# A change to a kernel

A Trainium2 kernel in raw Bass. Each change is traced through the code before it is run; then its result is given, and at the end why.

## The inputs

From the reference program:

~~~python
D_MODEL = 1024
BATCH = 1
SEQ = 512
DEPTH = 1
SSM_WIDTH = D_MODEL // 2
SSM_GROUP = 16
SSM_GROUPS = SSM_WIDTH // SSM_GROUP
SSM_STATE = 64
NSA_HEADS = 8
NSA_KV_GROUPS = 2
HEADS_PER_GROUP = NSA_HEADS // NSA_KV_GROUPS
HEAD_DIM = 64
NSA_WIDTH = NSA_HEADS * HEAD_DIM
CMP_STRIDE = 16
CMP_BLOCK = 2 * CMP_STRIDE
CMP_HIDDEN = 2 * HEAD_DIM
SEL_BLOCK = 64
SEL_TOP_K = 16
WINDOW = 512
Q_BLOCK = 128
D_FF = 4 * D_MODEL
N_MIXERS = 2
KV_WIDTH = 3 * 2 * NSA_KV_GROUPS * HEAD_DIM
IN_WIDTH = SSM_WIDTH + NSA_WIDTH + KV_WIDTH + 3 * NSA_HEADS + N_MIXERS * D_MODEL
EPS = 1e-6
NEG_INF = -1e30
FORCE_BONUS = 1e4
GRID_W = 64
CTX_LEN = 256
D_MIX = D_MODEL
ML_HEADS = 4
ML_HEAD_DIM = 128
ML_WIDTH = ML_HEADS * ML_HEAD_DIM
HG_HEADS = 4
HG_HEAD_DIM = 128
HG_WIDTH = HG_HEADS * HG_HEAD_DIM
ML_COLS = 4 * ML_WIDTH + 4 * ML_HEADS
HG_COLS = 5 * HG_WIDTH
IN_COLS = ML_COLS + HG_COLS
CONV_W = 3
D_FF_2 = 2816
ML_CHUNK = 64
HG_CHUNK = 32
N_MOD = 6
F32 = jnp.float32
def setup_inputs(seed=0):
    out = dict(first_inputs(seed))
    for name, value in second_inputs(seed + 1).items():
        if name != "x":
            out[name + "_2"] = value
    return out
def setup_inputs(seed=0):
    import zlib
    import numpy as np
    out = dict(_drawn_inputs(seed))
    spreads = {}
    factors = {'norm1_g': 6.871,
     'ssm_a_re': 200.0,
     'ssm_a_im': 67.976,
     'ssm_log_dt': 71.592,
     'ssm_b_re': 139.16,
     'ssm_b_im': 132.656,
     'ssm_c_re': 136.72,
     'ssm_c_im': 132.408,
     'ssm_b_glu': 62.05,
     'cmp_pe_k': 8.0,
     'cmp_pe_v': 2.999,
     'q_norm_g': 8.0,
     'k_norm_g': 8.0,
     'norm2_g': 3.147,
     'ctx_2': 5.391,
     'b_mod_2': 2.895,
     'norm1_w_2': 4.337,
     'mlstm_norm_w_2': 56.096,
     'hgrn_lb_logits_2': 24.356,
     'hgrn_norm_w_2': 4.666,
     'c_ctx_2': 4.317,
     'mlstm_conv_w_2': 5.318,
     'norm2_w_2': 8.0}
    for name, (base, spread) in spreads.items():
        noise = np.random.default_rng([zlib.crc32(name.encode()), seed]).standard_normal(out[name].shape)
        drawn = base * np.exp(spread * noise) if base else spread * noise
        out[name] = __import__('jax').numpy.asarray(drawn.astype(out[name].dtype))
    for name, factor in factors.items():
        out[name] = (out[name] * factor).astype(out[name].dtype)
    return out
~~~

## The kernel

This version passes the check below. Parts that the changes do not touch are left out, as marked.

~~~python
import concourse.bass as bass
from concourse import mybir
from contextlib import ExitStack
F32 = mybir.dt.float32
F32R = mybir.dt.float32r
U8 = mybir.dt.uint8
ACT = mybir.ActivationFunctionType
ALU = mybir.AluOpType
AX = mybir.AxisListType
ds = bass.ds
P = 128
T, C, D = 512, 256, 1024
S = C + T
TT, CT, DT = T // P, C // P, D // P
ST = CT + TT
EPS = 1e-6
GROUPS, GROUP, STATE = 32, 16, 64
STEP = P // GROUP
CHUNKS = T // STEP
UT = GROUPS * GROUP // P
# ... lines 21 to 28 left out
MH = 4
FF2 = 2816
F2T = FF2 // P
TAPS = 9
GRID_W, ROWS = 64, 8
NMOD = 6
VEC = {}
# ... lines 36 to 42 left out
    VEC[_name] = _at
    _at += _rows
VEC_COLS = _at
# ... lines 46 to 62 left out
T0, C0 = offsets(TILES), offsets(CHUNK_OF)
BANKS, SLOTS = 4, 2
# ... lines 65 to 79 left out
SEGS = (P + 1) * ST
SUMS = 2 * SEGS + 16
PRE_F, SUF_B, PRE_B, CTX_F = (2 * SEGS + k for k in (0, 4, 8, 10))
# ... lines 83 to 88 stand in the diff
        self.eng, self.sem, self.base, self.n = eng, sem, 0, 0
    def mark(self, ins):
        ins.then_inc(self.sem, 1)
        self.n += 1
        return self.base + self.n
    def wait(self, value):
        self.eng.wait_ge(self.sem, value)
    def __call__(self, ins):
        self.wait(self.mark(ins))
    def enter(self, i, steps):
        self.start, self.steps = self.base + self.n, steps
        self.base, self.n = self.start + i * steps, 0
    def leave(self, rounds):
        assert self.n == self.steps, f"{self.n} steps, not {self.steps}"
        self.base, self.n = self.start + rounds * self.steps, 0
def two_block_program(nc, a, out):
    ctx = ExitStack()
    with ctx:
        def sb(name, shape, dt=F32):
# ... lines 108 to 111 left out
        def sem(name):
            return ctx.enter_context(nc.semaphore(name))
# ... lines 114 to 124 left out
        vec = sb("vec", [P, VEC_COLS])
# ... lines 126 to 135 left out
        hT = sb("hT", [P, DT, T])
        ring = sb("ring", [P, SLOTS, DT * 2 * P])
# ... lines 138 to 145 left out
        arena = sb("arena", [P, ARENA])
        def area(at, *shape):
            n = 1
            for k in shape:
                n *= k
            v = arena[:, at:at + n]
            names = "abcd"[:len(shape)]
            if len(shape) > 1:
                v = v.rearrange(f"p ({' '.join(names)}) -> p {' '.join(names)}",
                                **{k: s for k, s in zip(names[1:], shape[1:])})
            return v
        K = 1024
# ... lines 158 to 226 left out
        ml_q = area(0, MH, T)
        hg_g = area(2 * K, MH, T)
        y_all = area(0, 2 * MH, T)
        ml_k = area(4 * K, MH, S)
# ... lines 231 to 237 left out
        hcT = area(at, DT, C)
# ... lines 239 to 252 left out
        at = W2 + CT * T + TT * T // 2 + 2 * TT * P
        y_tok = area(at, TT, P)
        squared = area(at + TT * P, TT, P)
        at = W2 + 6 * S
        assert W2 + 2 * SEGS + SUMS <= at and W2 + 4 * K + 2 * P <= at
        gcol = area(at, 2, ST, MH)
        floor = area(at + 2 * ST * MH, 2, TT, MH)
        amod = area(at + 2 * ST * MH + 2 * TT * MH, 3, DT)
        lb = area(at + 2 * ST * MH + 2 * TT * MH + 3 * DT, 3, 2, MH)
        at += 2 * ST * MH + 2 * TT * MH + 3 * DT + 6 * MH
# ... lines 263 to 275 stand in the diff
        gated = sq
        out_tok = area(0, TT, D)
# ... lines 278 to 285 stand in the diff
            if b < 0:
                return w[:, d, s, :]
            return w[:, d, s, b * P:] if d == 0 else w[:, d, s, 0:(b + 1) * P]
        banks = [ctx.enter_context(nc.psum_tensor(f"bank{i}", [P, T], F32)) for i in range(8)]
        acc = banks[:BANKS]
# ... lines 291 to 296 left out
        loaded = [sem(f"chunk_loaded{i}") for i in range(SLOTS)]
        chunk_used = sem("chunk_used")
        acc_full = sem("acc_full")
        acc_out = [sem(f"acc_out{i}") for i in range(BANKS)]
        dve_step, act_step, pool_step = sem("dve_step"), sem("act_step"), sem("pool_step")
        consts = sem("consts")
        params, x_in, w_small = sem("params"), sem("x_in"), sem("w_small")
        sq_ready, sq_used = sem("sq_ready"), sem("sq_used")
        rstd_ready, h_ready = sem("rstd_ready"), sem("h_ready")
        s5_exp, s5_angle, s5_sin, s5_small, s5_bbar, pows_ready = (
            sem(n) for n in ("s5_exp", "s5_angle", "s5_sin", "s5_small", "s5_bbar", "pows_ready"))
        ca_ready, rot_ready, decay_ready = (sem(n) for n in ("ca_ready", "rot_ready", "decay_ready"))
        u_out, u_in, toep_zero, toep_in = (sem(n) for n in ("u_out", "u_in", "toep_zero", "toep_in"))
        e_swapped, z_scanned, z_swapped, xprev_ready = (sem(n) for n in ("e_swapped", "z_scanned", "z_swapped", "xprev_ready"))
        y_out, y_in, y_sum, gelu_done, yssm_ready = (sem(n) for n in ("y_out", "y_in", "y_sum", "gelu_done", "yssm_ready"))
        silu_ready, mod_full, mod_out, mod_in, mod_flipped, mod_ready = (
            sem(n) for n in ("silu_ready", "mod_full", "mod_out", "mod_in", "mod_flipped", "mod_ready"))
        mod_stored = [sem(f"mod_stored{k}") for k in range(2)]
        kv_in, blocks_ready = sem("kv_in"), sem("blocks_ready")
        hid_full, hid_ready, kc_full, kc_sq, kc_mean, kc_ready, vc_full, vc_ready = (
            sem(n) for n in ("hid_full", "hid_ready", "kc_full", "kc_sq", "kc_mean", "kc_ready", "vc_full", "vc_ready"))
        qk_sq, qk_rstd, k_normed, k_dup = (sem(n) for n in ("qk_sq", "qk_rstd", "k_normed", "k_dup"))
        qn_ready, score_full, cscore_full, score_ready, prob_ready, cprob_ready = (
            sem(n) for n in ("qn_ready", "score_full", "cscore_full", "score_ready", "prob_ready", "cprob_ready"))
        pt_full, pt_out, cpt_out, o_full, o_ready = (sem(n) for n in ("pt_full", "pt_out", "cpt_out", "o_full", "o_ready"))
        merged_ready, x1_ready, act_hi_ready, act_ready = (
            sem(n) for n in ("merged_ready", "x1_ready", "act_hi_ready", "act_ready"))
        h_new_ready, h_hi_ready = sem("h_new_ready"), sem("h_hi_ready")
        hi_ready, split_ready, split_used = sem("hi_ready"), sem("split_ready"), sem("split_used")
        stored = sem("stored")
        ctx_in, h_scaled = sem("ctx_in"), sem("h_scaled")
        g16_ready, rows_in, neg_ready, ln_ready, rows_ready, max_out, cols_ready = (
            sem(n) for n in ("g16_ready", "rows_in", "neg_ready", "ln_ready", "rows_ready", "max_out", "cols_ready"))
        lb_logit, lb_sig, lb_ready, same_ready, ones_ready = (
            sem(n) for n in ("lb_logit", "lb_sig", "lb_ready", "same_ready", "ones_ready"))
        z_ctx, z_ready, f_ready, logf_ready, sums_ready, sums_kept = (
            sem(n) for n in ("z_ctx", "z_ready", "f_ready", "logf_ready", "sums_ready", "sums_kept"))
        diff_ready, exp_ready, kq_ready, hg_o, hg_rstd, hg_y, hg_flipped, hg_done = (
            sem(n) for n in ("diff_ready", "exp_ready", "kq_ready", "hg_o", "hg_rstd", "hg_y", "hg_flipped", "hg_done"))
        max_in, qk_conv, qk_ready, gap_ready, w_ready, p_ready, p_masked, ml_o, ml_h, ml_rstd, ml_y = (
            sem(n) for n in ("max_in", "qk_conv", "qk_ready", "gap_ready", "w_ready", "p_ready", "p_masked", "ml_o",
# ... lines 338 to 343 stand in the diff
            return vrows[VEC[name] - at:VEC[name] - at + n, tile, 0:src.shape[1]], src
        def of128(ap):
# ... lines 346 to 349 left out
        param_loads += [rows(0, "hgrn_lb_logits_2", a["hgrn_lb_logits_2"].rearrange("d l (r c) -> (d l r) c", c=P)),
                        rows(VEC0, "mlstm_conv_w_2", a["mlstm_conv_w_2"][0].rearrange("y x (r c) -> (y x r) c", c=P), 1),
# ... lines 352 to 384 left out
        def full(eng, t, more=0):
            eng.wait_ge(acc_full, t + 1 + more)
        def copied(eng, t, more=0):
            eng.wait_ge(acc_out[t % BANKS], t // BANKS + 1 + more)
        def out_of(t, ins):
            ins.then_inc(acc_out[t % BANKS], 1)
# ... lines 391 to 397 left out
        def _(sp):
# ... lines 399 to 406 left out
            def columns(n, w, at, width, **kw):
                dst = ring[:, n % SLOTS, 0:DT * width].rearrange("p (k n) -> p k n", n=width)
# ... lines 409 to 424 left out
            for n in range(2):
                w1 = (a["cmp_wk1"], a["cmp_wv1"])[n][0].rearrange("(k p) n -> p k n", p=P)
                c = C0["cmp"] + n
                dst = ring[:, c % SLOTS, :].rearrange("p (k n) -> p k n", n=P)
# ... lines 429 to 433 left out
            dst = ring[:, g % SLOTS, :].rearrange("p (k n) -> p k n", k=UT)
            load(g, (dst[:, 0:2], w_glu[:, 0:2]), (dst[:, 2:4], w_glu[:, 2:4]))
            gates_at = gate_at + 3 * HEADS
            with sp.Fori(0, DT) as i:
                for m, w in enumerate((a["w_proj_ssm"], a["w_proj_nsa"])):
                    n = C0["merge"] + m
                    dst = ring[:, n % SLOTS, 0:12 * P].rearrange("p (k n) -> p k n", n=P)
# ... lines 441 to 464 left out
            for m, at in enumerate((hg_at + 3 * MH * P, 2 * MH * P)):
                for k in range(2):
                    n = C0["v2"] + 2 * m + k
                    dst = ring[:, n % SLOTS, :].rearrange("p (k n) -> p k n", k=DT // 2)
# ... lines 469 to 471 left out
            def pairs(n, w, ats, i, per, split=None):
                dst = ring[:, n % SLOTS, :].rearrange("p (m k n) -> p m k n", m=2, k=DT)
# ... lines 474 to 481 left out
            with sp.Fori(0, MH) as i:
                for k in range(2):
                    n = C0["ml_o"] + k
                    dst = ring[:, n % SLOTS, 0:DT // 2 * P].rearrange("p (k n) -> p k n", n=P)
# ... lines 486 to 488 left out
            for h, width2 in enumerate(F2_HALF):
# ... lines 490 to 502 left out
                with sp.Fori(0, 2) as i:
                    for k in range(4):
                        dst = ring[:, (n + k) % SLOTS, 0:width2 * P].rearrange("p (k n) -> p k n", n=P)
# ... lines 506 to 516 left out
        def _(pool):
# ... lines 518 to 533 left out
            def cols(k):
# ... lines 535 to 607 left out
            for d in range(2):
                pool.dma_start(m_scr[d], row_f[0:MH, d, C:S]).then_inc(max_out, 16)
# ... lines 610 to 625 left out
                    pool.tensor_tensor(q_[:, :, :, 1], upto(0, 1)[:, :, :, 1], mid_f, ALU.subtract)\
                        .then_inc(diff_ready, 1)
            pool.wait_ge(hg_done, MH)
# ... lines 629 to 635 stand in the diff
                for n in range(2 * TT):
                    b, d = divmod(n, 2)
# ... lines 638 to 644 stand in the diff
                pool.wait_ge(hi_ready, q + 1 + more)
                pool.tensor_tensor(w_lo[:, n % SLOTS, :], ring[:, n % SLOTS, :], value(w_hi[:, n % SLOTS, :]), ALU.subtract)\
                    .then_inc(split_ready, 1)
            for k in range(2):
                low(C0["up2_0"] + k, SPLITS1 + k)
            for h, width2 in enumerate(F2_HALF):
                n, q = C0[f"up2_{h}"], SPLIT0[f"up2_{h}"]
                done = h * F2_HALF[0]
                def gate(i, j):
                    pool.wait_ge(silu2_ready, done + 2 * i + j + 1)
                    pool.tensor_tensor(gated[:, j], conv[:, 2 * j], conv[:, 2 * j + 1], ALU.mult).then_inc(gated_ready, 1)
                def gated_low(i, j):
                    pool.wait_ge(gated_hi_ready, done + 2 * i + j + 1)
# ... lines 658 to 668 left out
                last = width2 // 2 - 1
# ... lines 670 to 686 left out
        def _(pe):
            def claim(t, more=0):
                if t >= BANKS:
                    pe.wait_ge(acc_out[t % BANKS], t // BANKS + more)
            def arrived(n, more=0):
                pe.wait_ge(loaded[n % SLOTS], 32 * (n // SLOTS + 1) + 32 * more)
# ... lines 693 to 846 left out
            with pe.Fori(0, KVG) as gi:
                def scores(n):
                    hg, tt = divmod(n, TT)
# ... lines 850 to 972 left out
            for m in range(2):
                n = C0["v2"] + 2 * m
                arrived(n)
                for b in range(ST):
                    t = T0["v2"] + ST * m + b
                    claim(t)
                    for k in range(DT):
# ... lines 980 to 984 left out
                        if (b, k) in ((0, 0), (ST - 1, DT // 2)):
                            ins.then_inc(chunk_used, 1)
                    ins.then_inc(acc_full, 1)
# ... lines 988 to 997 left out
            ins.then_inc(acc_full, 1)
            with pe.Fori(0, MH) as i:
                t = T0["hg_in"]
                for c in range(2):
# ... lines 1002 to 1004 left out
                    for m in range(2):
                        b = t + 2 * c + m
                        claim(b, i)
                        for k in range(DT):
                            ins = pe.matmul(acc[b % BANKS][:], w[:, m, k, :], hT[:, k, :], start=k == 0, stop=k == DT - 1)
                            if m == 0 and k == 0:
                                ins.then_inc(chunk_used, 1)
                        ins.then_inc(acc_full, 1)
                        if m != c:
                            if c == 0:
                                pe.wait_ge(z_ready, i + 1)
                            for k in range(DT):
                                ins = pe.matmul(banks[5][:, c * C:(c + 1) * C], w[:, m, k, :], hcT[:, k, :],
                                                start=k == 0, stop=k == DT - 1)
                            ins.then_inc(z_ctx, 1)
# ... lines 1020 to 1035 stand in the diff
                    ins.then_inc(acc_full, 1)
                for u in range(UNITS):
                    tiles = unit_tiles(u)
                    for b in tiles:
                        claim(b, 4 * i)
                    pe.wait_ge(kq_ready, UNITS * i + u + 1)
                    o = [acc[b % BANKS] for b in tiles]
                    k_, q_ = ek[:, u % 2, :], eq[:, u % 2, :]
                    for s in range(TT):
# ... lines 1045 to 1049 left out
                        elif u == HALVES:
                            other = C if s < 2 else 0
                            ins = pe.matmul(o[s // 2][:, s % 2 * C:(s % 2 + 1) * C], ks, q_[:, other:other + C],
                                            start=True, stop=True)
                            if s % 2:
                                ins.then_inc(acc_full, 1)
                        else:
                            c, d = divmod(s, 2)
                            ins = pe.matmul(o[c][:], k_[:, d * C + c * P:d * C + (c + 1) * P], (q_, eq_b[:])[d],
                                            start=d == 0, stop=d == 1)
                            if d:
# ... lines 1061 to 1068 stand in the diff
                            w = a_ctx[:, s, b * P:(b + 1) * P]
                        elif s - CT == b:
                            w = a_own[:, b, :]
                        elif s - CT == b ^ 1:
                            w = a_pair[:, s - CT, :]
                        else:
                            w = a_half[:, s - CT, b % 2 * P:(b % 2 + 1) * P]
# ... lines 1076 to 1080 left out
                    ins = flip(banks[6][:, b * P:(b + 1) * P], y_tok[:, b, :])
                ins.then_inc(hg_flipped, 1)
            pe.wait_ge(hg_done, MH)
# ... lines 1084 to 1110 stand in the diff
                        srcs = [s for s in range(ST) if s < CT or (s - CT <= b if d == 0 else s - CT >= b)]
                        for s in srcs:
                            ins = pe.matmul(banks[4 + b][:, d * (P + 1):(d + 1) * (P + 1)],
                                            weight[:, d, s, b * P:(b + 1) * P],
# ... lines 1115 to 1120 stand in the diff
                    ins = flip(acc[(t + 7) % BANKS][:, b * P:(b + 1) * P], h_tok[:, b, :])
                ins.then_inc(acc_full, 1)
            for b in range(MH * 8 - 4, MH * 8):
                copied(pe, T0["ml"] + b)
# ... lines 1125 to 1127 left out
            for h, width2 in enumerate(F2_HALF):
                n, q, t = C0[f"up2_{h}"], SPLIT0[f"up2_{h}"], T0[f"up2_{h}"]
                with pe.Fori(0, width2 // 2) as i:
                    for c in range(2):
                        pe.wait_ge(split_ready, q + c + 1 + 2 * i)
                        for m in range(2):
# ... lines 1134 to 1136 left out
                            product(acc[b % BANKS][:], w, (hT_hi, h_lo), n + c, i, m == 0, True, True).then_inc(acc_full, 1)
                n, q, t = C0[f"down2_{h}"], SPLIT0[f"down2_{h}"], T0[f"down2_{h}"]
                pe.wait_ge(act2_ready, h * F2_HALF[0] + width2)
                with pe.Fori(0, 2) as i:
                    for c in range(4):
# ... lines 1142 to 1144 left out
                        product(acc[(t + c) % BANKS][:], w, (act_hi, act_lo), n + c, i, True, True, True).then_inc(acc_full, 1)
            mean_square(norms + 3 * DT, 5 * DT, T)
            pe.wait_ge(out_ready, DT)
            for t in range(TT):
                for k in range(2):
# ... lines 1150 to 1153 left out
                    ins.then_inc(acc_full, 1)
        @block.scalar
        def _(sc):
# ... lines 1157 to 1165 left out
            for dst, src in param_loads:
                sc.dma_start(dst, src).then_inc(params, 16)
# ... lines 1168 to 1436 left out
            with sc.Fori(0, MH) as i:
# ... lines 1438 to 1445 left out
                def decay(dst, x, bias=None, sign=1):
                    dst = dst.rearrange("p (a n) -> p a n", n=P) if len(dst.shape) == 2 else dst
# ... lines 1448 to 1450 left out
                def exps(u):
# ... lines 1452 to 1466 left out
                    elif u == HALVES:
# ... lines 1468 to 1474 left out
                        ins = decay(qs[3], upto(0, CT + 3, 1), total(0, CT + 2))
                    else:
# ... lines 1477 to 1480 left out
                        for s in range(TT):
                            decay(qs[s], upto(0, CT + s, 1), over(PRE_F + s - 1) if s else None)
                            ins = decay(eq_b[:, s * P:(s + 1) * P], upto(1, CT + s, 0), over(SUF_B + s), -1)
# ... lines 1484 to 1495 stand in the diff
                    full(sc, b, 16 * i)
                    out_of(b, sc.copy(dst.rearrange("p s n -> p (s n)") if len(dst.shape) == 3 else dst, acc[b % BANKS][:]))
                weights(unit_tiles(PAIRS)[0], a_pair)
                exps(CONTEXT)
                for k in range(2):
                    weights(unit_tiles(HALVES)[k], a_half[:, 2 * k:2 * k + 2])
                for k in range(2):
                    weights(unit_tiles(CONTEXT)[k], a_ctx[:, k])
                step.enter(i, TT + 1)
                sc.wait_ge(hg_o, i + 1)
                for b in range(TT):
                    last = step.mark(sc.activation(squared[:, b, :], banks[4][:, b * P:(b + 1) * P], ACT.Square,
                                                   accum_out=stat2[:, 0, b:b + 1]))
                step.wait(last)
# ... lines 1510 to 1523 stand in the diff
                    w = targets(weight, d, s)
                    sc.activation(w, w, ACT.Exp, scale=-1.0).then_inc(w_ready, 1)
                step.enter(i, TT + 1)
                for b in range(TT):
                    sc.wait_ge(ml_h, TT * i + b + 1)
                    last = step.mark(sc.activation(squared[:, b, :], h_tok[:, b, :], ACT.Square,
                                                   accum_out=stat2[:, 0, TT + b:TT + b + 1]))
# ... lines 1531 to 1536 stand in the diff
            sc.wait_ge(x1_ready, 3)
            squares(xT, T, 4 * DT)
# ... lines 1539 to 1541 left out
            for c in range(DT):
                sc.wait_ge(h_scaled, 2 * DT + c + 1)
                step(sc.activation(h_new[:, c, :], h_new[:, c, :], ACT.Identity, bias=mod[:, 3 * DT + c, 0:1]))
                sc.copy(hT_hi[:, c, :], h_new[:, c, :]).then_inc(h_hi_ready, 1)
            for h, width2 in enumerate(F2_HALF):
                n, q, t = C0[f"up2_{h}"], SPLIT0[f"up2_{h}"], T0[f"up2_{h}"]
                done = h * F2_HALF[0]
                def copies(i, j, later):
                    for k in (2 * j, 2 * j + 1):
                        b = t + k
                        full(sc, b, 4 * i)
                        sc.wait_ge(conv_ready, 2 * done + 4 * i + k + 1)
                        sc.copy(raw[:, k], acc[b % BANKS][:])
                        if later:
                            sc.wait_ge(gated_ready, done + 2 * i + j - 1)
                        centre = TAPS // 2 * 2 * F2T + k % 2 * F2T + j + done
                        out_of(b, sc.mul(conv[:, k], acc[b % BANKS][:], ffn_taps[:, ds(i * 2 + centre, 1)]))
                def silu(i, j):
                    sc.wait_ge(conv_ready, 4 + 2 * done + 4 * i + 2 * j + 2)
                    sc.activation(conv[:, 2 * j], conv[:, 2 * j], ACT.Silu).then_inc(silu2_ready, 1)
                def gated_high(i, j):
                    sc.wait_ge(gated_ready, done + 2 * i + j + 1)
                    sc.copy(act_hi[:, ds(2 * i + j, 1), :], gated[:, j].unsqueeze(1)).then_inc(gated_hi_ready, 1)
# ... lines 1565 to 1575 left out
                last = width2 // 2 - 1
# ... lines 1577 to 1602 left out
        def _(ve):
# ... lines 1604 to 1606 left out
            def complex_product(oc, os, xc, xs, yc, ys, n):
                t = [ptmp[:, k // 2, k % 2 * 256:k % 2 * 256 + n * GROUPS].rearrange("p (k g) -> p k g", g=GROUPS)
                     for k in range(4)]
                for o, x, y in zip(t, (xc, xs, xc, xs), (yc, ys, ys, yc)):
                    last = step.mark(product(o, x, y))
# ... lines 1612 to 1614 left out
            def newton(y, mean, t):
                step(product(t, y, y))
                last = ve.scalar_tensor_tensor(t, mean, EPS, t, ALU.add, ALU.mult)
# ... lines 1618 to 1657 left out
            while m < STEP:
                shape = [P, m, GROUPS]
# ... lines 1660 to 1662 left out
            xc, xs = s5[:, COS:COS + 1], s5[:, SIN:SIN + 1]
            for n in range(3):
# ... lines 1665 to 1667 left out
                xc, xs = oc, os
# ... lines 1669 to 1694 left out
            def cols(k):
# ... lines 1696 to 1712 left out
            while m < CHUNKS:
# ... lines 1714 to 1721 left out
                for b in range(0, m, 16):
                    w = min(16, m)
                    shape = [P, GROUPS, w]
# ... lines 1725 to 1799 left out
            with ve.Fori(0, KVG) as gi:
# ... lines 1801 to 1806 left out
                def maxima(n):
                    hg, tt = divmod(n, TT)
# ... lines 1809 to 1820 left out
                    for m in range(2):
                        last = step.mark(ve.tensor_tensor_reduce(
# ... lines 1823 to 1826 left out
                def weights(n):
                    hg, tt = divmod(n, TT)
# ... lines 1829 to 1833 left out
                def combine(n, weighed):
                    hg, tt = divmod(n, TT)
# ... lines 1836 to 1955 left out
            for k, (name, scale, col) in enumerate((("norm1_w_2", 1, 0), ("norm1_w_2", 1, 1), ("norm2_w_2", 4, 0))):
                last = step.mark(ve.scalar_tensor_tensor(amod[:, k], mod[:, scale * DT:(scale + 1) * DT, col], 1.0,
# ... lines 1958 to 1991 left out
            with ve.Fori(0, MH) as i:
# ... lines 1993 to 2002 left out
                for d in range(2):
                    for b in range(ST):
                        last = step.mark(scan(s1[:, d, b, 1:], logf[:, d, b, 1:], 0.0, ALU.add))
                step.wait(last)
                tot = [s1[:, d, CT:, P] for d in range(2)]
                step.mark(scan(sums1[:, PRE_F:PRE_F + TT], tot[0], 0.0, ALU.add))
                step.mark(scan(sums1[:, SUF_B:SUF_B + TT][:, ::-1], tot[1][:, ::-1], 0.0, ALU.add))
# ... lines 2010 to 2019 stand in the diff
                q = hg_q[:, ds(i, 1), :].rearrange("p o n -> p (o n)")
                def decayed(u):
                    k_, q_ = ek[:, u % 2, :], eq[:, u % 2, :]
                    if u == DIAG:
                        full(ve, unit_tiles(u - 2)[0], 16 * i)
                        ve.tensor_tensor(k_, k_of(0), k_of(1), ALU.add)
                        ve.tensor_scalar(q_, q, P ** -0.5, None, ALU.mult).then_inc(kq_ready, 1)
                        return
                    ve.wait_ge(exp_ready, (UNITS - 1) * i + u + (u < DIAG))
# ... lines 2029 to 2038 left out
                    else:
                        for d in range(2):
                            half = slice(d * C, (d + 1) * C)
                            product(k_[:, half], k_[:, half], k_of(d, 0))
                        ve.scalar_tensor_tensor(eq_b[:], eq_b[:], P ** -0.5, q, ALU.mult, ALU.mult)
                    ve.scalar_tensor_tensor(q_, q_, P ** -0.5, q, ALU.mult, ALU.mult).then_inc(kq_ready, 1)
                def assemble(u):
                    b = unit_tiles(u)[0]
                    full(ve, b, 16 * i)
                    own = acc[b % BANKS][:].rearrange("p (s n) -> p s n", n=P)
# ... lines 2049 to 2055 stand in the diff
                for u in range(UNITS):
# ... lines 2057 to 2062 stand in the diff
                ins.then_inc(hg_y, 1)
                ve.wait_ge(hg_flipped, i + 1)
# ... lines 2065 to 2109 stand in the diff
                    x = targets(cummax.unsqueeze(2).to_broadcast([P, 2, ST, T]), d, s)
                    ve.tensor_scalar(targets(weight, d, s), x, gcol[:, d, s, ds(i, 1)], 0.0, ALU.subtract, ALU.max)\
# ... lines 2112 to 2118 stand in the diff
                    ins = ve.scalar_tensor_tensor(w, targets(x, d, s), P ** -0.5, w, ALU.mult, ALU.mult)
                    if d:
# ... lines 2121 to 2124 left out
                for b in range(TT):
                    ve.wait_ge(ml_o, TT * i + b + 1)
                    x = banks[4 + b][:, P:2 * P + 2:P + 1]
                    last = step.mark(ve.tensor_copy(den[:, :, b], x))
                step.wait(last)
# ... lines 2130 to 2132 left out
                for b in range(TT):
                    last = step.mark(ve.tensor_scalar(h_tok[:, b, :], banks[4 + b][:, 0:P], den[:, 0, b:b + 1], None, ALU.mult))
                step.wait(last)
                for b in range(TT):
                    ve.scalar_tensor_tensor(h_tok[:, b, :], banks[4 + b][:, P + 1:2 * P + 1], den[:, 1, b:b + 1],
                                            h_tok[:, b, :], ALU.mult, ALU.add).then_inc(ml_h, 1)
                ve.wait_ge(ml_rstd, i + 1)
                for b in range(TT):
# ... lines 2141 to 2147 stand in the diff
                step.leave(MH)
            residual("out2", 2, 2)
            residual_done("out2")
            free(ve, chunk_used)
# ... lines 2152 to 2199 left out
~~~

## The check

Each version is built for the chip and then run in the instruction-level simulator with its race detector on. The run must end, and the outputs must be finite and agree with the reference within bounds. A version can fail by a data race, a semaphore race, a deadlock, NaN or inf, wrong values, a read of memory that it has not written, or a refusal by the build. The simulator fills memory that was never written with NaN and refuses most reads of bytes that still belong to an earlier tile.

## Change 1, to the kernel above

~~~diff
--- before.py
+++ after.py
@@ -83,6 +83,7 @@
 LEVELS = (64, 32, 16, 8, 4, 2, 1)
 UNITS = 11
 DIAG, PAIRS, HALVES, CONTEXT = 7, 8, 9, 10
+ML_AFTER = 1, 3, 3
 TINY = 1e-37
 class Steps:
     def __init__(self, eng, sem):
@@ -263,13 +264,15 @@
         stat2 = area(at, 4, 2 * TT)
         assert at + 8 * TT <= ARENA
         W3 = 7 * K
-        qc = area(W3, T)
-        kc2 = area(W3 + T, S)
-        cummax = area(W3 + T + S, 2, T)
-        o_sig = area(W3 + 3 * T + S, T)
-        h_tok = area(W3 + 4 * T + S, TT, P)
-        weight = area(W3 + 5 * T + S, 2, ST, T)
-        assert W3 + 5 * T + S + 2 * ST * T <= 15 * K + MH * SUMS
+        qc = area(W3, MH, T)
+        kc2 = area(W3 + MH * T, MH, S)
+        W4 = W3 + MH * (T + S)
+        cummax = area(W4, 2, T)
+        o_sig = area(W4 + 2 * T, T)
+        h_tok = area(W4 + 3 * T, TT, P)
+        weight = area(W4 + 4 * T, 2, ST, T)
+        keys = area(W4 + 4 * T + 2 * ST * T, S)
+        assert W4 + 4 * T + 2 * ST * T + S <= 15 * K + MH * SUMS
         causal = area(W2, 2, P)
         raw = area(28 * K, 4, T)
         conv = area(30 * K, 4, T)
@@ -278,8 +281,10 @@
         sums_v = sums[:, :, 0:2 * SEGS].rearrange("p h (d a n) -> p h d a n", d=2, a=ST)
         ek, eq, eq_b = sq, root, rstd
         def unit_tiles(u):
-            t = T0["hg"] + 3
-            return [t + u] if u < HALVES else [t + HALVES + 2 * (u - HALVES) + k for k in range(2)]
+            t = T0["hg"] + u + sum(u > v for v in ML_AFTER)
+            return [t] if u < HALVES else [t + u - HALVES + k for k in range(2)]
+        def ml_tile(m):
+            return unit_tiles(ML_AFTER[m])[0] + 1 + ML_AFTER[0:m].count(ML_AFTER[m])
         m_scr = nc.dram_tensor("m_scr", (2, MH, T), F32, kind="Internal").ap()
         def targets(w, d, s):
             b = s - CT
@@ -338,6 +343,7 @@
                              "ml_h", "ml_rstd", "ml_y"))
         conv_ready, silu2_ready, gated_ready, gated_hi_ready, act2_ready = (
             sem(n) for n in ("conv_ready", "silu2_ready", "gated_ready", "gated_hi_ready", "act2_ready"))
+        keys_ready = sem("keys_ready")
         out_ready = sem("out_ready")
         def rows(at, name, src, tile=0):
             n = src.shape[0]
@@ -629,7 +635,9 @@
             for d, sign_ in enumerate((1, -1)):
                 step(pool.memset(causal[:, d], 1.0))
                 step(select(causal[:, d], ALU.is_ge, 0.0, 0, [[sign_, P]], -sign_))
+            pool.wait_ge(qk_ready, 2)
             with pool.Fori(0, MH) as i:
+                pool.tensor_copy(keys.unsqueeze(1), kc2[:, ds(i, 1), :]).then_inc(keys_ready, 1)
                 pool.wait_ge(gap_ready, 2 * ST * (i + 1))
                 for d in range(2):
                     pool.dma_start(cummax[:, d, :], m_scr[d, ds(i, 1), :].partition_broadcast(P)).then_inc(max_in, 16)
@@ -638,7 +646,7 @@
                     if d == 0:
                         pool.wait_ge(p_ready, ST * i + CT + b + 1)
                     else:
-                        copied(pool, T0["ml"] + 1 + CT + b, 2 * i)
+                        copied(pool, T0["ml"] + CT + b, 2 * i)
                     w = weight[:, d, CT + b, b * P:(b + 1) * P]
                     pool.tensor_tensor(w, w, causal[:, d], ALU.mult).then_inc(p_masked, 1)
             def low(n, q, more=0):
@@ -1020,16 +1028,16 @@
             for b in range(ST):
                 copied(pe, T0["v2"] + b)
             with pe.Fori(0, MH) as i:
-                t = T0["hg"]
-                for m, (c, src) in enumerate(((0, hT), (1, hT), (1, hcT))):
+                def ml_project(m):
+                    c, src, b = min(m, 1), (hT, hT, hcT)[m], ml_tile(m)
                     n = C0["ml_in"] + c
                     if m < 2:
                         arrived(n, i)
                     w = ring[:, n % SLOTS, 0:DT * P].rearrange("p (k n) -> p k n", k=DT)
-                    claim(t + m, 4 * i)
+                    claim(b, 4 * i)
                     cols = C if m == 2 else T
                     for k in range(DT):
-                        ins = pe.matmul(acc[(t + m) % BANKS][:, 0:cols], w[:, k, :], src[:, k, :],
+                        ins = pe.matmul(acc[b % BANKS][:, 0:cols], w[:, k, :], src[:, k, :],
                                         start=k == 0, stop=k == DT - 1)
                         if m < 2 and k == 0:
                             ins.then_inc(chunk_used, 1)
@@ -1061,8 +1069,11 @@
                                 ins.then_inc(acc_full, 1)
                     if u <= PAIRS:
                         ins.then_inc(acc_full, 1)
+                    for m in range(3):
+                        if ML_AFTER[m] == u:
+                            ml_project(m)
                 for b in range(16 - BANKS, 16):
-                    copied(pe, t + b, 4 * i)
+                    copied(pe, T0["hg"] + b, 4 * i)
                 for b in range(TT):
                     for s in range(ST):
                         if s < CT:
@@ -1084,27 +1095,18 @@
             for b in range(ST):
                 copied(pe, T0["v2"] + ST + b)
             pe.wait_ge(ones_ready, 1)
+            pe.wait_ge(qk_ready, 2)
             with pe.Fori(0, MH) as i:
                 t = T0["ml"]
-                claim(t, 2 * i)
-                for c in range(2):
-                    n = C0["ml_o"] + c
-                    arrived(n, i)
-                    w = ring[:, n % SLOTS, 0:DT // 2 * P].rearrange("p (k n) -> p k n", n=P)
-                    for k in range(DT // 2):
-                        ins = pe.matmul(acc[t % BANKS][:], w[:, k, :], hT[:, c * DT // 2 + k, :],
-                                        start=c == 0 and k == 0, stop=c == 1 and k == DT // 2 - 1)
-                        if k == 0:
-                            ins.then_inc(chunk_used, 1)
-                ins.then_inc(acc_full, 1)
-                pe.wait_ge(qk_ready, 3 * i + 3)
+                pe.wait_ge(keys_ready, i + 1)
                 for s in range(ST):
-                    b = t + 1 + s
+                    b = t + s
                     claim(b, 2 * i)
-                    pe.matmul(acc[b % BANKS][:], kc2[:, s * P:(s + 1) * P], qc, start=True, stop=True).then_inc(acc_full, 1)
+                    pe.matmul(acc[b % BANKS][:], keys[:, s * P:(s + 1) * P], qc[:, ds(i, 1), :].rearrange("p o n -> p (o n)"),
+                              start=True, stop=True).then_inc(acc_full, 1)
                 pe.wait_ge(p_ready, ST * (i + 1))
                 for s in range(ST - BANKS, ST):
-                    copied(pe, t + 1 + s, 2 * i)
+                    copied(pe, t + s, 2 * i)
                 pe.wait_ge(p_masked, 2 * TT * (i + 1))
                 for b in range(TT):
                     for d in range(2):
@@ -1115,6 +1117,17 @@
                                             ml_v[:, s, ds(i, 1), :].rearrange("p o n -> p (o n)"),
                                             start=s == srcs[0], stop=s == srcs[-1])
                     ins.then_inc(ml_o, 1)
+                claim(t + 6, 2 * i)
+                for c in range(2):
+                    n = C0["ml_o"] + c
+                    arrived(n, i)
+                    w = ring[:, n % SLOTS, 0:DT // 2 * P].rearrange("p (k n) -> p k n", n=P)
+                    for k in range(DT // 2):
+                        ins = pe.matmul(acc[(t + 6) % BANKS][:], w[:, k, :], hT[:, c * DT // 2 + k, :],
+                                        start=c == 0 and k == 0, stop=c == 1 and k == DT // 2 - 1)
+                        if k == 0:
+                            ins.then_inc(chunk_used, 1)
+                ins.then_inc(acc_full, 1)
                 claim(t + 7, 2 * i)
                 pe.wait_ge(ml_y, i + 1)
                 for b in range(TT):
@@ -1484,12 +1497,14 @@
                     ins.then_inc(exp_ready, 1)
                 exps(0)
                 exps(1)
-                for m in range(3):
-                    full(sc, t + m, 16 * i)
-                    dst = (ml_q[:, ds(i, 1), :], ml_k[:, ds(i, 1), C:], ml_k[:, ds(i, 1), 0:C])[m]
-                    out_of(t + m, sc.copy(dst, acc[(t + m) % BANKS][:, 0:(T, T, C)[m]].unsqueeze(1)))
                 for u in range(2, DIAG):
                     exps(u)
+                    for m in range(3):
+                        if ML_AFTER[m] == u - 1:
+                            b = ml_tile(m)
+                            full(sc, b, 16 * i)
+                            dst = (ml_q[:, ds(i, 1), :], ml_k[:, ds(i, 1), C:], ml_k[:, ds(i, 1), 0:C])[m]
+                            out_of(b, sc.copy(dst, acc[b % BANKS][:, 0:(T, T, C)[m]].unsqueeze(1)))
                 exps(PAIRS)
                 exps(HALVES)
                 def weights(b, dst):
@@ -1510,14 +1525,11 @@
                 step(sc.activation(stat2[:, 1, 0:TT], stat2[:, 0, 0:TT], ACT.Ln, scale=1.0 / P, bias=eps[:]))
                 sc.activation(stat2[:, 2, 0:TT], stat2[:, 1, 0:TT], ACT.Exp, scale=-0.5).then_inc(hg_rstd, 1)
                 step.leave(MH)
+            sc.wait_ge(qk_conv, 3 * MH)
+            for x in (qc, kc2):
+                sc.activation(x, x, ACT.Silu).then_inc(qk_ready, 1)
             with sc.Fori(0, MH) as i:
                 t = T0["ml"]
-                for m, x in enumerate((kc2[:, 0:C], qc, kc2[:, C:])):
-                    sc.wait_ge(qk_conv, 3 * i + m + 1)
-                    sc.activation(x, x, ACT.Silu).then_inc(qk_ready, 1)
-                full(sc, t, 8 * i)
-                copied(sc, t - 1, 2 * i)
-                out_of(t, sc.activation(o_sig, acc[t % BANKS][:], ACT.Sigmoid))
                 for n in range(2 * ST):
                     s, d = divmod(n, 2)
                     sc.wait_ge(gap_ready, 2 * ST * i + 2 * ST + n + 1)
@@ -1531,6 +1543,9 @@
                 step.wait(last)
                 step(sc.activation(stat2[:, 1, TT:], stat2[:, 0, TT:], ACT.Ln, scale=1.0 / P, bias=eps[:]))
                 sc.activation(stat2[:, 2, TT:], stat2[:, 1, TT:], ACT.Exp, scale=-0.5).then_inc(ml_rstd, 1)
+                full(sc, t + 6, 8 * i)
+                copied(sc, t - 1, 2 * i)
+                out_of(t + 6, sc.activation(o_sig, acc[(t + 6) % BANKS][:], ACT.Sigmoid))
                 step.leave(MH)
             full(sc, T0["out2"])
             high(C0["up2_0"], SPLITS1, free=True)
@@ -2010,10 +2025,36 @@
                 step.mark(scan(sums1[:, PRE_B:PRE_B + 2], tot[1][:, 0:2], 0.0, ALU.add))
                 scan(sums1[:, CTX_F:CTX_F + CT], s1[:, 0, 0:CT, P], 0.0, ALU.add).then_inc(sums_ready, 1)
                 step.leave(MH)
+            def convolve(chains, done):
+                rounds = []
+                for out, src, rows_, col, first in chains:
+                    taps = [4] + [k for k in range(TAPS) if k != 4 and (rows_ > 1 or k // 3 == 1)]
+                    for n, k in enumerate(taps[1 - first:]):
+                        dy, dx = k // 3 - 1, k % 3 - 1
+                        w = out.shape[-1] // rows_
+                        o, x = (v.rearrange("p (y x) -> p y x", x=w) for v in (out, src))
+                        ys, xs = slice(max(0, -dy), rows_ - max(0, dy)), slice(max(0, -dx), w - max(0, dx))
+                        yt, xt = (slice(v.start + e, v.stop + e) for v, e in ((ys, dy), (xs, dx)))
+                        rounds += [[]] if n >= len(rounds) else []
+                        rounds[n].append((o[:, ys, xs], x[:, yt, xt], col(k), k == 4, k == taps[-1]))
+                for ops in rounds:
+                    last = None
+                    for o, x, c, alone, final in ops:
+                        if alone:
+                            ins = ve.tensor_scalar(o, x, c, None, ALU.mult)
+                        else:
+                            ins = ve.scalar_tensor_tensor(o, x, c, o, ALU.mult, ALU.add)
+                        if final:
+                            ins.then_inc(done, 1)
+                        else:
+                            last = step.mark(ins)
+                    if last is not None:
+                        step.wait(last)
             ve.wait_ge(same_ready, len(LEVELS))
             ve.wait_ge(sums_kept, MH + 1)
             step.wait(step.base + step.n)
             with ve.Fori(0, MH) as i:
+                step.enter(i, 2 * (TAPS - 1) + 2)
                 def k_of(d, at=C):
                     n = T if at else C
                     return hg_k[:, ds(i, 1), d, at:at + n].rearrange("p o n -> p (o n)")
@@ -2049,7 +2090,7 @@
                     if u == 0:
                         out_of(b, ve.tensor_copy(a_own, own))
                         return
-                    copied(ve, b - 1, 4 * i)
+                    copied(ve, unit_tiles(u - 1)[0], 4 * i)
                     ve.memset(tick[:, 0:1], 0.0)
                     mask = same[:, u - 1, :].unsqueeze(1).to_broadcast([P, TT, P])
                     out_of(b, ve.copy_predicated(a_own, mask, own))
@@ -2057,6 +2098,15 @@
                     decayed(u)
                     if 1 <= u <= DIAG + 1:
                         assemble(u - 1)
+                def of(x):
+                    return x[:, ds(i, 1), :].rearrange("p o n -> p (o n)")
+                for m in range(3):
+                    copied(ve, ml_tile(m), 4 * i)
+                def chain(out, src, rows_, head):
+                    return (out, src.rearrange("p o n -> p (o n)"), rows_,
+                            lambda k: vec[:, ds(i + VEC["mlstm_conv_w_2"] + k * DT + head, 1)], 1)
+                convolve([chain(of(qc), ml_q[:, ds(i, 1), :], ROWS, 0), chain(of(kc2)[:, C:], ml_k[:, ds(i, 1), C:], ROWS, MH),
+                          chain(of(kc2)[:, 0:C], ml_k[:, ds(i, 1), 0:C], 1, MH)], qk_conv)
                 ve.wait_ge(hg_rstd, i + 1)
                 for b in range(TT):
                     ins = ve.tensor_scalar(y_tok[:, b, :], banks[4][:, b * P:(b + 1) * P], stat2[:, 2, b:b + 1], None, ALU.mult)
@@ -2065,45 +2115,14 @@
                 g = hg_g[:, ds(i, 1), :]
                 ve.scalar_tensor_tensor(g, banks[6][:].unsqueeze(1), vec[:, ds(i + VEC["hgrn_norm_w_2"], 1)], g,
                                         ALU.mult, ALU.mult).then_inc(hg_done, 1)
-            def convolve(chains, done):
-                rounds = []
-                for out, src, rows_, col, first in chains:
-                    taps = [4] + [k for k in range(TAPS) if k != 4 and (rows_ > 1 or k // 3 == 1)]
-                    for n, k in enumerate(taps[1 - first:]):
-                        dy, dx = k // 3 - 1, k % 3 - 1
-                        w = out.shape[-1] // rows_
-                        o, x = (v.rearrange("p (y x) -> p y x", x=w) for v in (out, src))
-                        ys, xs = slice(max(0, -dy), rows_ - max(0, dy)), slice(max(0, -dx), w - max(0, dx))
-                        yt, xt = (slice(v.start + e, v.stop + e) for v, e in ((ys, dy), (xs, dx)))
-                        rounds += [[]] if n >= len(rounds) else []
-                        rounds[n].append((o[:, ys, xs], x[:, yt, xt], col(k), k == 4, k == taps[-1]))
-                for ops in rounds:
-                    last = None
-                    for o, x, c, alone, final in ops:
-                        if alone:
-                            ins = ve.tensor_scalar(o, x, c, None, ALU.mult)
-                        else:
-                            ins = ve.scalar_tensor_tensor(o, x, c, o, ALU.mult, ALU.add)
-                        if final:
-                            ins.then_inc(done, 1)
-                        else:
-                            last = step.mark(ins)
-                    if last is not None:
-                        step.wait(last)
+                step.leave(MH)
             free(ve, gap_ready, 2 * ST)
             ve.wait_ge(hg_done, MH)
             ve.wait_ge(cols_ready, 1)
             copied(ve, T0["gate_cols"])
             with ve.Fori(0, MH) as i:
-                step.enter(i, 2 * (TAPS - 1) + 2 + 2 * TT + 3)
+                step.enter(i, 2 * TT + 3)
                 t = T0["ml"]
-                for m in range(3):
-                    copied(ve, T0["hg"] + m, 4 * i)
-                def chain(out, src, rows_, head):
-                    return (out, src.rearrange("p o n -> p (o n)"), rows_,
-                            lambda k: vec[:, ds(i + VEC["mlstm_conv_w_2"] + k * DT + head, 1)], 1)
-                convolve([chain(qc, ml_q[:, ds(i, 1), :], ROWS, 0), chain(kc2[:, C:], ml_k[:, ds(i, 1), C:], ROWS, MH),
-                          chain(kc2[:, 0:C], ml_k[:, ds(i, 1), 0:C], 1, MH)], qk_conv)
                 ve.wait_ge(max_in, 32 * (i + 1))
                 for n in range(2 * ST):
                     s, d = divmod(n, 2)
@@ -2112,7 +2131,7 @@
                       .then_inc(gap_ready, 1)
                 for n in range(2 * ST):
                     s, d = divmod(n, 2)
-                    w, b = targets(weight, d, s), t + 1 + s
+                    w, b = targets(weight, d, s), t + s
                     full(ve, b, 8 * i)
                     ve.wait_ge(w_ready, 2 * ST * i + n + 1)
                     x = acc[b % BANKS][:].unsqueeze(1).unsqueeze(1).to_broadcast([P, 2, ST, T])
@@ -2141,7 +2160,7 @@
                     ins = ve.tensor_scalar(h_tok[:, b, :], h_tok[:, b, :], stat2[:, 2, TT + b:TT + b + 1], None, ALU.mult)
                 ins.then_inc(ml_y, 1)
                 full(ve, t + 7, 8 * i)
-                copied(ve, t, 2 * i)
+                copied(ve, t + 6, 2 * i)
                 out_of(t + 7, ve.scalar_tensor_tensor(ml_q[:, ds(i, 1), :], acc[(t + 7) % BANKS][:].unsqueeze(1),
                                                       vec[:, ds(i + VEC["mlstm_norm_w_2"], 1)], o_sig.unsqueeze(1),
                                                       ALU.mult, ALU.mult))
~~~

### Trace

1. The hunks in order.
 - `ML_AFTER = 1, 3, 3`, a new constant.
 - Arena: `qc` and `kc2` hold all four heads, the other names shift, and `keys` is new.
 - `unit_tiles` is renumbered and `ml_tile` added.
 - `keys_ready` is a new semaphore.
 - Pool: waits `qk_ready`, copies `kc2[i]` to `keys`, and uses score tile `CT + b`.
 - PE, hg loop: projections move between units.
 - PE, ml loop: scores on t..t+5, output gate on t+6.
 - ACT: moved evacuations, two whole-buffer Silus, later sigmoid.
 - DVE: `convolve` enters the hg loop, with changed step counts and tile numbers.

2. Space. `W3` = 7168 and `W4` = 7168 + 4·(512+768) = 12288. `cummax` ends at 13312, `o_sig` at 13824, `h_tok` at 14336, `weight` at 20480 and `keys` at 21248. SEGS = 129·6 = 774 and SUMS = 1564, so the limit is 15360 + 6256 = 21616. The assertion holds, with 368 words spare.

3. Tile numbers, relative to T0["hg"]. Units 0..8 give 0, 1, 3, 4, 7, 8, 9, 10, 11. HALVES: 9+3 = 12, giving 12 and 13. CONTEXT: 10+3 = 13, plus 1, giving 14 and 15. `ml_tile` gives 1+1 = 2, then 4+1 = 5, then 4+1+1 = 6. All sixteen numbers appear once. PE issues unit 1, tile 2, units 2 and 3, tiles 5 and 6, unit 4, so `acc_full` rises in tile order.

4. Does a bank semaphore get increments from two engines without order? Residue 2 has tiles 2 and 6 (ACT), 10 (DVE) and 14 (ACT). Before tile 10, `claim` waits for tile 6's evacuation, and `full` for 10 follows PE's write. On the next head, `claim(b, 4 * i)` for tile 2 waits for the previous tile 14. The increments are serial.

5. Can the hg loop lock up? ACT does exps(0), (1), (2), then `full` for tile 2. PE reaches tile 2 after unit 1, which needs only exps(1) and DVE's `decayed(1)`. After exps(4) ACT waits for tiles 5 and 6. PE reaches them after unit 3; tile 5 claims tile 1, evacuated by `assemble(1)` at DVE's u=2, and tile 6 claims tile 2, already copied. Tiles 9 and 10 claim 5 and 6, which ACT copies without needing them. `decayed(7)` needs unit 5, tile 8, which claims tile 4; `assemble(3)` frees that at u=4. There is no cycle in the printed waits. The waits inside `exps` are left out.

6. Ring. ml_in chunk 0 is used after unit 1, chunk 1 after unit 3, with m=2 reusing chunk 1 before the next chunk begins. `chunk_used` fires at the first matmul of each chunk, once each, as before. ml_o chunks keep their place in order. The moved block takes nothing away from SP.

7. Does writing `qc[i]` and `kc2[i]` in the hg loop hit live data? The definitions of `hg_q` and `hg_k` are left out. Their sizes, from indexing, are 4·512 = 2048 and 4·2·768 = 6144, together 8192, exactly the span 7K to 15K below the sums. With q first, `qc[i]` lies on `hg_q[i]`, and `kc2[i]` covers words 768i..768i+767 of `hg_k`, whose head i starts at 1536i. For i=0 that is head 0, for i=1 head 0's second half, for i=3 (2304..3071) head 1. Only the current or finished heads are touched. Printed readers of these are DVE's `decayed`, all issued through u=10 before `convolve`. DVE is strict FIFO and the Trainium skill says the next op starts only after the pipe empties, so overwriting after reading is ordered. The opposite order of q and k would put kc2[0] in head 1, but no printed line shows it.

8. `convolve` inputs. The three `copied(ve, ml_tile(m), 4 * i)` waits cover ACT's writes of `ml_q` and both parts of `ml_k`. Chains have 9, 9 and 3 taps. Non-final marks are 8+8+2 = 18, equal to `2 * (TAPS - 1) + 2`. Every round with a later dependent is followed by `step.wait`, which satisfies the skill's warning about same-engine read-after-write. Final increments: 3 per head, 12 in all, and ACT waits `3 * MH` = 12. The ml loop keeps TT + TT + 3 = 11 marks, matching `2 * TT + 3`.

9. The Silus. ACT processes `qc` and `kc2` in place after 12, each adding one to `qk_ready`. PE and Pool wait for 2. In-order ACT and a maximum of 2 leave no ambiguity. All columns are written: T per head for qc, C plus T for kc2. The central tap covers the complete row range, so no stale element stays.

10. `keys`. Pool copies SBUF to SBUF, legal for it. PE waits `keys_ready` i+1. Is `keys` rewritten while PE reads it? Before head i+1, Pool passed `copied(pool, T0["ml"] + CT + 3, 2 * i)`, tile t+5, the last score tile; its evacuation follows the last key matmul. On head 0 it lies over head 3's sums, and `pool.wait_ge(hg_done, MH)` comes first; exps and Pool differences feeding head 3 precede that through `kq_ready` and `hg_o`.

11. ML tiles. Scores are t..t+5; DVE's `t + s`, Pool's `CT + b` and PE's s=2..5 agree. Tile t+6 claims t+2, t+7 claims t+3; next t claims t+4. PE puts the gate after `ml_o` and before waiting `ml_y`. ACT makes `ml_rstd` first, then waits t+6; DVE makes `ml_y` from `ml_rstd`, then waits t+7 and `copied(ve, t + 6, 2 * i)`. No circle.

12. `o_sig` reuse: ACT's `copied(sc, t - 1, 2 * i)` waits for the previous head's t+7, whose evacuation is DVE's read of `o_sig`. The new DVE wait on t+6 orders this head's write before its read. That closes both directions.

13. `weight` and `cummax` now lie further into the hg and sums areas. The cummax DMA follows Pool's `hg_done` wait; DVE's weight writes follow its own wait on `hg_done`. ACT's last sums reads precede `hg_rstd`, hence `hg_done`. ACT's Exp on `weight` waits for `gap_ready`, whose offset is unchanged.

14. Weighing. No fault is established. The riskiest new access is `convolve` writing `qc`/`kc2` in the hg loop, over data that head i just used; DVE order after `decayed(10)` and the index comparison 768(i+1) ≤ 1536(i+1) close it, subject to the unprinted placement. The forecast is a pass.

Verdict before the run: it passes the check (chance of passing: 82 in 100).

### Result

The version failed with a data race.

~~~text
RaceCondition: Single-core race (core 0)
WRITE(arena) without proper synchronization with prior op READ(arena) which is DVE instruction #1121, but this WRITE is only synchronized with DVE instructions through #1112.
Prior Instruction I-8827 : DVE TensorScalarPtr out=[dt.float32@root_set:[[1024, 128], [1, 512]]] in=[dt.float32@root_set:[[1024, 128], [1, 512]], 0.08838834764831845, dt.float32@arena_set:R[DVE_tmp_8646][[34656, 128], [1, 512]]] op0=AluOpType.mult reverse0=False op1=AluOpType.mult reverse1=False apply_transpose=False is_tensor_scalar_addr=False is_scalar_tensor_tensor=True is_tensor_tensor_scan=False negate_second_output=False  update:S[kq_ready]++1
Current Instruction I-8831 : DVE TensorScalarPtr out=[dt.float32@arena_set:R[DVE_tmp_8646][[34656, 128], [1, 512]]] in=[dt.float32@arena_set:R[DVE_tmp_8834][[34656, 128], [1, 512]], dt.float32@vec_set:R[DVE_tmp_8840][[308, 128], [1, 1]]] op0=AluOpType.mult reverse0=False op1=AluOpType.bypass reverse1=False apply_transpose=False is_tensor_scalar_addr=False is_scalar_tensor_tensor=False is_tensor_tensor_scan=False negate_second_output=False  update:S[dve_step]++1
~~~

## Trying a fix

The READ is DVE instruction #1121, I-8827: its 0.0883... is `P ** -0.5`, and its `kq_ready` update marks the final line of `decayed`. It reads `q`, `hg_q[i]`. The WRITE, I-8831, starts at the same register R[DVE_tmp_8646]: it is the centre tap of the first chain, into `qc[i]`, updating `dve_step`. DVE is synchronized only through #1112. The hunk that moves `convolve` behind the unit loop set this off: `copied(ve, ml_tile(m), 4 * i)` waits for ACT, never for `decayed(CONTEXT)`. Step 7 treated queue order as completion. A repair must wait for that last read before any chain writes. `UNITS * (i + 1)` counts all eleven `kq_ready` increments of each head. One wait before `convolve` protects `qc` and both parts of `kc2`, likely over `hg_k`.

~~~diff
--- before.py
+++ after.py
@@ -2106,4 +2106,5 @@
                     return (out, src.rearrange("p o n -> p (o n)"), rows_,
                             lambda k: vec[:, ds(i + VEC["mlstm_conv_w_2"] + k * DT + head, 1)], 1)
+                ve.wait_ge(kq_ready, UNITS * (i + 1))
                 convolve([chain(of(qc), ml_q[:, ds(i, 1), :], ROWS, 0), chain(of(kc2)[:, C:], ml_k[:, ds(i, 1), C:], ROWS, MH),
                           chain(of(kc2)[:, 0:C], ml_k[:, ds(i, 1), 0:C], 1, MH)], qk_conv)
~~~

The wait requires the final `kq_ready` increment of head i, so the reads in `decayed` are complete before `convolve` overwrites them. DVE has already issued all eleven increments, so it waits for nothing it has yet to issue. No step count, tile number or area changes. The remaining risk is a second race over left-out readers of the `hg_q` and `hg_k` span, or in the changed `weight`, `keys` and gate order. The printed waits cover these, so a pass is expected. Chance of passing: 83 in 100.

The patched version passed the check.

The run confirms that the added wait closes the reported race and that no other fault hid behind it; the patched version was not run on a chip. The wait cures the missing completion order. It gives up only issuing the first taps before the last `decayed` has completed, and keeps every part of the change. The run did not test `kc2` apart from `qc`, and that `kc2` lies over `hg_k` rests on left-out lines, as "likely" says.

## Why change 1 failed

The deciding rule comes from the message: queue order on the vector engine does not count as synchronization for a write after a read. Before the change, `convolve` stood in the ml loop, behind `ve.wait_ge(hg_done, MH)`. The last of those increments comes from a vector instruction later than every `decayed`, so that wait protected these bytes.

Whether a chip would be harmed stays unclear. The Trainium skill's page "VectorE: DVE Perf Modes" measures stale same-engine reads after writes, not this reverse order; it describes a pipe-emptying gap, then says an instruction that is not held starts earlier.

The trace in hindsight. Step 7 went wrong. It found the overlap of `qc[i]` with `hg_q[i]`, then closed it with "DVE is strict FIFO and the Trainium skill says the next op starts only after the pipe empties". The same page adds that an instruction that is not held starts earlier, and that the gap does not make a same-engine read after a write safe. A FIFO of issue was taken for a completion wait.

The printed code showed the gap: between `decayed(10)` and the first tap, no wait on `kq_ready` or `dve_step` reaches the reader. The patched version adds one on `kq_ready`.

Step 8 looked at the waits for ACT's writes and at those between taps, but not for one before the first tap that covers `decayed(10)`'s read. Step 14 repeated step 7's closure. The bank, space and step counts in steps 2, 3 and 8 recount correctly.

To carry over. When a block moves so that a vector write lands on bytes that an earlier vector instruction reads, look between them for an explicit drain or for a semaphore wait that is met only after that reader has completed, through its own increment or through one ordered after it; this race detector does not accept queue order in its place.
